# A change to a kernel

A Trainium2 kernel in raw Bass. Each change is traced through the code before it is run; then its result is given, and at the end why.

## The inputs

From the reference program:

~~~python
D_MODEL = 1024
BATCH = 1
SEQ = 256
DEPTH = 2
CHUNK = 64
Q_BLOCK = 128
NORM_EPS = 1e-6
RWKV_HEADS = 8
RWKV_HEAD_DIM = 64
RWKV_WIDTH = RWKV_HEADS * RWKV_HEAD_DIM
DECAY_LORA = 64
ICLR_LORA = 64
GATE_LORA = 128
DECAY_SCALE = math.exp(-0.5)
LNX_EPS = 64e-5
MLA_HEADS = 8
Q_LORA = 384
KV_LORA = 256
QK_NOPE = 64
QK_ROPE = 32
V_HEAD = 64
ROPE_THETA = 10000.0
D_FF = 2816
N_EXPERTS = 8
TOP_K = 2
D_FF_EXPERT = 3584
N_DENSE = (DEPTH + 1) // 2
N_MOE = DEPTH // 2
SHIFT_SIZES = (RWKV_WIDTH, RWKV_WIDTH, RWKV_WIDTH, DECAY_LORA, ICLR_LORA, GATE_LORA)
REST_SIZES = (Q_LORA, KV_LORA, QK_ROPE, D_MODEL, D_MODEL)
SHIFT_WIDTH = sum(SHIFT_SIZES)
IN_WIDTH = SHIFT_WIDTH + sum(REST_SIZES)
HEAD_DIM = 64
A_HEADS = 8
IDX_HEADS = 4
IDX_DIM = 64
TOPK_MAX = 256
B_HEADS = 4
B_VDIM = 2 * HEAD_DIM
D_A = A_HEADS * HEAD_DIM
D_B = B_HEADS * B_VDIM
FFN_HIDDEN = -(-8 * D_MODEL // (3 * 256)) * 256
EPS = 1e-6
DENSE_Q_BLOCK = 128
SPARSE_Q_BLOCK = 32
POS_OFFSET_MAX = 4096
def setup_inputs(seed=0):
    out = dict(first_inputs(seed))
    for name, value in second_inputs(seed + 1).items():
        if name != "x":
            out[name + "_2"] = value
    return out
def setup_inputs(seed=0):
    import zlib
    import numpy as np
    out = dict(_drawn_inputs(seed))
    spreads = {}
    factors = {'a0': 3.275,
     'k_k': 4.222,
     'lnx_g': 3.534,
     'lnx_b': 4.752,
     'q_norm': 7.506,
     'kv_norm': 3.501,
     'router_b': 3.096,
     'a_q_norm_2': 8.0,
     'a_k_norm_2': 8.0,
     'idx_k_norm_2': 3.684,
     'b_q_norm_2': 4.416,
     'b_k_norm_2': 4.991,
     'b_subln_2': 3.488}
    for name, (base, spread) in spreads.items():
        noise = np.random.default_rng([zlib.crc32(name.encode()), seed]).standard_normal(out[name].shape)
        drawn = base * np.exp(spread * noise) if base else spread * noise
        out[name] = __import__('jax').numpy.asarray(drawn.astype(out[name].dtype))
    for name, factor in factors.items():
        out[name] = (out[name] * factor).astype(out[name].dtype)
    return out
~~~

## The kernel

This version passes the check below. Parts that the changes do not touch are left out, as marked.

~~~python
import math
from contextlib import ExitStack
import numpy as np
import concourse.bass as bass
import concourse.mybir as mybir
F32 = mybir.dt.float32
I32 = mybir.dt.int32
ALU = mybir.AluOpType
ACT = mybir.ActivationFunctionType
AX = mybir.AxisListType
P = 128
T = 256
TT = T // P
D = 1024
KD = D // P
# ... lines 16 to 22 left out
SHIFT_M = 14
SHIFT_W = SHIFT_M * P
FF = 2816
FF_E = 3584
EXPERTS = 8
FW = 256
SLOTS = 6
NB = 4
# ... lines 31 to 37 left out
STRIP = 32
# ... lines 39 to 47 left out
LATE = NS * STRIP - 3 * STRIP
FE = 512
CHUNKS_E = FF_E // FE
WIDE = 5
WAYS = 512
# ... lines 53 to 103 left out
    def put(name, a, rows=slice(0, P)):
# ... lines 105 to 145 left out
class Turns:
    def __init__(self, n):
        self.n, self.pos, self.done, self.per = n, 0, [0] * n, 0
    def next(self):
        b = self.pos % self.n
        self.pos += 1
        k = self.done[b]
        self.done[b] += 1
        return b, k, self.per
    def start(self, per):
        self.pos = -(-self.pos // self.n) * self.n
        self.before, self.per = list(self.done), per
# ... lines 158 to 160 left out
        self.done = [b + trips * (d - b) for b, d in zip(self.before, self.done)]
def build(nc, A, out):
    ctx = ExitStack()
    with ctx:
        def sb(name, shape, dt=F32):
            return ctx.enter_context(nc.sbuf_tensor(name, shape, dt))
        def sem(name):
            return ctx.enter_context(nc.semaphore(name))
        ring = sb("ring", [P, SLOTS, 2048])
# ... lines 170 to 176 left out
        sh = sb("sh", [P, SHIFT_M, T])
# ... lines 178 to 193 left out
        bank = [ctx.enter_context(nc.psum_tensor(f"bank{i}", [P, 512], F32)) for i in range(NB)]
        accum = ctx.enter_context(nc.psum_tensor("accum", [P, KD, T], F32))
        area = [b[:, :] for b in bank] + [accum[:, 2 * i:2 * i + 2, :].rearrange("p j t -> p (j t)") for i in range(4)]
        ring_loaded = [sem(f"ring_loaded{i}") for i in range(SLOTS)]
# ... lines 198 to 200 left out
        dve_step, act_step = sem("dve_step"), sem("act_step")
        silu_ready = sem("silu_ready")
        acc_full = sem("acc_full")
# ... lines 204 to 212 left out
        h_ready = sem("h_ready")
# ... lines 214 to 244 left out
        x_squared, squares_added = sem("x_squared"), sem("squares_added")
        state_ready = sem("state_ready")
        tanh_w = sem("tanh_w")
        up_in = sem("up_in")
        vectors_in, vectors_first = sem("vectors_in"), sem("vectors_first")
        vectors_zeroed = sem("vectors_zeroed")
# ... lines 251 to 256 stand in the diff
            sent[name] = sent.get(name, 0) + 1
            return 1
        def counts_of(who):
# ... lines 260 to 262 left out
            def next_of(name, per=1):
                k = heard[who, name] = heard.get((who, name), 0) + per
                return k
            def read_out(key):
                b, k, per = used_banks[key]
                return drained[b], count(k + 1, per)
            def full(key):
                b, k, per = used_banks[key]
                return filled[b], count(k + 1, per)
            def stepped():
                steps[0] += 1
                return steps[0]
            return reg, count, next_of, read_out, full, stepped
        def psum_of(key):
            return area[used_banks[key][0]]
        def reader_of(key):
            return drained[used_banks[key][0]]
        W4 = w4[:, :]
        def slot4(i, n=1):
            return W4[:, i * 1024:(i + n) * 1024]
        def tiles(i, n):
            return W4[:, i * 1024:i * 1024 + n * T].rearrange("p (j t) -> p j t", t=T)
        def chunk_heads(i):
            return slot4(i)[:, 0:512].rearrange("p (h t) -> p h t", t=64)
        def c(name, lo=0, hi=None):
# ... lines 288 to 317 left out
        Z4, T4, Loff = [chunk_heads(2), chunk_heads(15)], [chunk_heads(3), chunk_heads(14)], [chunk_heads(6), chunk_heads(1)]
# ... lines 319 to 324 left out
        bon = tiles(19, 4)
        yT, ysq = tiles(14, 4), tiles(15, 4)
        sq = h
        MV = sh[:, 0:4, :].rearrange("p (a b) t -> p a (b t)", a=TT)
        U = sh[:, 4:8, :].rearrange("p (a b) t -> p a (b t)", a=TT)
        sqk, rsk, sqa, rsy = tiles(16, 4), tiles(17, 4), tiles(0, 5), tiles(18, 4)
        rs = tiles(2, 8)
        mrg1 = tiles(12, 8)
        qraw, qsin, qrot, krot = tiles(0, 8), tiles(2, 8), tiles(4, 8), tiles(6, 8)
        mvn = slot4(8).rearrange("p (a n) -> p a n", a=TT)
        sm1, pb1, pT1 = (slot4(i)[:, 0:768].rearrange("p (b n) -> p b n", b=2) for i in (9, 10, 1))
        oT1 = tiles(15, 4)
        tmp1 = tiles(16, 4)
# ... lines 338 to 343 stand in the diff
        wide = [ring[:, 2 * i:2 * i + 2, :].rearrange("p a n -> p (a n)") for i in range(3)] + \
            [W4[:, wide_at + 4096 * i:wide_at + 4096 * (i + 1)] for i in range(2)]
        h_nat = sg[:, 0:8, :].rearrange("p (a k) t -> p a (k t)", a=TT)
        pick_in = sh[:, 0:6, :].rearrange("p j t -> p (j t)").rearrange("p (a s) -> p a s", a=TT)
        pick_out = sh[:, 6:12, :]
# ... lines 349 to 354 left out
        def hidT(j, lo, hi):
            return h[:, 2 * j:2 * j + 2, :].rearrange("p m t -> p (m t)")[:, lo:hi] if j < 4 else \
# ... lines 357 to 380 left out
        keys, ranks, ids, key_of, left, most, more, need = (words(8) for _ in range(8))
        upto, before, base, nth_at, nth_rank = (words(8) for _ in range(5))
# ... lines 383 to 403 left out
        def _(pe):
            reg, count, next_of, read_out, full, stepped = counts_of("pe")
            banks, beside, slots = Turns(NB), ([3], [0] * 4), Turns(SLOTS)
            release, wide_release = [], []
            def mm(o, lhsT, rhs, start=True, stop=True, last=False, skip=False):
                ins = nc.tensor.matmul(o, lhsT, rhs, start=start, stop=stop, skip_group_check=skip)
                if wide_release and not last:
                    ins.then_inc(wide_used[wide_release.pop(0)], 1)
                elif release and not last:
                    ins.then_inc(ring_used[release.pop(0)], 1)
                return ins
# ... lines 415 to 430 left out
            def take_at(key, b):
                if b >= NB:
                    k = beside[1][b - NB]
                    beside[1][b - NB] += 1
                else:
                    k = banks.done[b]
                    banks.done[b] += 1
                used_banks[key] = b, k, 0
                if k:
                    pe.wait_ge(drained[b], k)
                return area[b], filled[b]
            def piece(kc, n=None):
                s, k, per = slots.next()
                n = n or 2048 // kc
                pe.wait_ge(ring_loaded[s], count(k + 1, per) * 16)
                return s, (lambda k0, lo, hi: ring[:, s, k0 * n + lo:k0 * n + hi])
# ... lines 447 to 450 left out
            def sumsq(tag, groups, src=sq, take=take):
                pe.wait_ge(squared, next_of("squared"))
                for g, js in enumerate(groups):
                    t, f = take(tag + (g,))
                    contract(t[:, 0:T], len(js), lambda k: ones[:, :], lambda k: src[:, js[k], :]).then_inc(f, 1)
            def sums(tag, mat, n, src, take=take):
# ... lines 457 to 476 left out
            def attention(tag, q_of, k_of, v_of, rows, take_scores, beside=None, first=None):
# ... lines 478 to 497 left out
                for hd in range(n):
# ... lines 499 to 512 left out
                    mm(t[rows(hd), P:T], v_of(hd, 1), pT[:, hd % 2, T:T + P], False, True, last=True,
                       skip=True).then_inc(f, 1)
# ... lines 515 to 524 left out
            def first_norm_sums(tag):
                place = []
                def pair(p):
                    if p == 0:
                        place.extend(take(tag + (0,)))
                    t, f = place
                    pe.wait_ge(x_squared, next_of("x_squared"))
                    for k in (2 * p, 2 * p + 1):
                        ins = mm(t[:, 0:T], ones[:, :], sq[:, k, :], k == 0, k == KD - 1, last=k == KD - 1)
                    if p == 3:
                        ins.then_inc(f, 1)
# ... lines 536 to 551 left out
            def norm_sums(tag, take=take, single=False):
                def pair(p):
                    if p < 3:
                        return
                    t, f = zeroed_columns(tag + (0,), take)
                    one_ = ones[:, 0:1]
                    if single:
                        pe.wait_ge(squares_added, next_of("squares_added"))
                        column_sums(t, 0, sq, one_)
                        pe.wait_ge(x_squared, next_of("x_squared", 4))
                        column_sums(t, 6, sq, one_)
                        pe.wait_ge(x_squared, next_of("x_squared"))
                    else:
                        pe.wait_ge(squares_added, next_of("squares_added"))
                        column_sums(t, 0, sq, one_)
                        column_sums(t, 1, sq, one_)
                        pe.wait_ge(x_squared, next_of("x_squared", 3))
                        column_sums(t, 4, sq, one_)
                        column_sums(t, 5, sq, one_)
                        pe.wait_ge(x_squared, next_of("x_squared"))
                        column_sums(t, 6, sq, one_)
                        pe.wait_ge(x_squared, next_of("x_squared"))
                    column_sums(t, 7, sq, one_, True).then_inc(f, 1)
                    norm_rows(tag, 2, take)
                    keep_busy(4 if tag[0] in ("n1", "n2") else 2)
                return pair
            def two_norm_sums():
                def pair(p):
                    if p < 3:
                        return
                    (t0, f0), (t1, f1) = zeroed_columns(("nf", 0)), zeroed_columns(("m1", 0, 0))
                    keep_busy(8)
                    pe.wait_ge(squares_added, next_of("squares_added"))
                    for k, squares in ((0, 6), (6, 2), (7, 2)):
                        pe.wait_ge(x_squared, next_of("x_squared", squares))
                        column_sums(t1, k, sq, c("eps", 0, 1))
                        ins = column_sums(t1, k, sqg, ones[:, 0:1], k == 7)
                    ins.then_inc(f1, 1)
                    for k in (0, 6, 7):
                        ins = column_sums(t0, k, sq, ones[:, 0:1], k == 7)
                    ins.then_inc(f0, 1)
                    norm_rows(("m1", 0), 2)
                    norm_rows(("nf",), 6)
                return pair
            def normed_h(k):
                pe.wait_ge(h_ready, next_of("h_ready"))
                return h[:, k, :]
            def project_tile(tag, kt, src, at, held):
# ... lines 600 to 604 left out
                contract(t[:, 0:T], kt, lambda k: w(k, m * P, m * P + P), lambda k: src[:, k, :]).then_inc(f, 1)
                if m == 16 // kt - 1:
                    release.append(s)
            def project(tag, kt, src, pair=None, parts=None):
                def part(at, k):
                    if parts and at == 0:
                        pe.wait_ge(parts, next_of("merged"))
                    return src[:, k, :]
                n = 2048 // kt
                for q in range(D // n):
                    s, w = piece(kt)
                    for m in range(n // P):
                        at = q * (n // P) + m
                        t, f = take(tag + (at,))
                        contract(t[:, 0:T], kt, lambda k: w(k, m * P, m * P + P), lambda k: part(at, k)).then_inc(f, 1)
# ... lines 620 to 624 left out
            def ffn_up(key, first):
                s1, w1 = piece(8)
                s3, w3 = piece(8)
                for m in range(2):
                    t, f = take(key + (m,))
                    for half, w in ((0, w1), (1, w3)):
                        for k in range(KD):
                            moving = normed_h(k) if first and m == half == 0 else h[:, k, :]
                            ins = mm(t[:, half * T:half * T + T], w(k, m * P, m * P + P), moving,
                                     k == 0, k == KD - 1, last=(half == 1 and k == KD - 1))
                    ins.then_inc(f, 1)
                release.extend([s1, s3])
            def ffn_down(key, b, opens=False):
                s2, w2 = piece(2)
# ... lines 639 to 644 left out
            def ffn_last(key, b, pair):
                s2, w2 = piece(2)
                for k in range(2):
                    pe.wait_ge(*read_out(key + (k,)))
                for m in range(KD):
# ... lines 650 to 652 left out
                    if m % 2:
                        ins.then_inc(acc_full, one("acc_full"))
# ... lines 655 to 668 left out
            def folded_columns():
                pe.wait_ge(*read_out(("mods",)))
                t, f = take(("mod_columns",))
                for w in range(2):
                    for m in range(2):
                        ins = mm(t[:, 24 * w + 12 * m:24 * w + 12 * m + 12], mods_rows[:, w * T + m * P:w * T + (m + 1) * P],
                                 c("pick_q"), last=True, skip=True)
                ins.then_inc(f, 1)
            def ffn(key, rows, pair):
                n, mods = FF // FW, key == ("ffn", 0)
                for i in range(n):
                    ffn_up(key + (i,), i == 0)
                    if mods and i == n - 1:
                        fold_mods()
                    if i == 0:
                        pe.wait_ge(*read_out(rows))
                    else:
                        ffn_down(key + (i - 1,), (i - 1) % 2, i == 1)
# ... lines 687 to 692 stand in the diff
                for m in range(4):
                    ins = nc.tensor.transpose(t[:, m * P:(m + 1) * P], hid_e[:, j, m * P:(m + 1) * P], ident)
                ins.then_inc(f, 1)
            def turn_picks(n):
                t, f = take_at(("picks", n), 4 + n % 2)
# ... lines 698 to 707 left out
            def experts(norm):
# ... lines 709 to 750 left out
                def weights(n, s):
                    w = wide[n % WIDE]
                    r, q = STRIPS[s]
                    if r is not None:
                        return w[:, r * WAYS:(r + 1) * WAYS]
                    if q < NJ:
                        return w[:, bass.ds(way[q] * WAYS, WAYS)]
                    return copies[n % 2][:, q - SPARE, :]
                for n, (kind, i, k) in enumerate(PIECES):
                    first, last = (k == 0, k == KD - 1) if kind != "d" else (True, True)
# ... lines 761 to 828 left out
            first = first_norm_sums(("n1", 0))
# ... lines 830 to 841 left out
            for l in range(2):
                rest_at, mods_at, held = [0], [0], [None]
                def rest_tile():
# ... lines 845 to 850 left out
                    lo, M, at = tile
# ... lines 852 to 1092 left out
                pe.wait_ge(x_ready, next_of("x_ready", 5))
            for l in range(2):
# ... lines 1095 to 1119 left out
                def gate_tiles(tag, hd):
                    for m in GATES_AT[tag][hd + 1]:
# ... lines 1122 to 1125 left out
                        lo = m % 2 * P
                        contract(t[:, 0:T], KD, lambda k: w(k, lo, lo + P), lambda k: h[:, k, :]).then_inc(f, 1)
# ... lines 1128 to 1132 left out
                    gate_tiles("A", hd)
# ... lines 1134 to 1186 left out
                          lambda hd, kt: avn[:, kt, hd * 64:hd * 64 + 64], side, take_beside, beside_a)
                pe.wait_ge(ysub, next_of("ysub"))
                project(("ub", l), 4, oB2)
# ... lines 1190 to 1196 stand in the diff
                pe.wait_ge(x_ready, next_of("x_ready", 2))
                for a in range(TT):
                    t, f = take(("out", a, g))
# ... lines 1200 to 1203 left out
        def _(act):
            reg, count, next_of, read_out, full, stepped = counts_of("act")
            def fn(o, i, f, **kw):
                return nc.scalar.activation(o, i, f, **kw)
            def square_pair(p):
                fn(sq[:, 2 * p:2 * p + 2, :], x[:, 2 * p:2 * p + 2, :], ACT.Square).then_inc(x_squared, one("x_squared"))
# ... lines 1210 to 1235 left out
            def table_of_roots():
                fn(ncol[:, 9:10], ones[:, 0:1], ACT.Sqrt)
            def projected_squares(name, l):
# ... lines 1239 to 1243 left out
                for k in (6, 7):
                    act.wait_ge(*read_out((name, l, k)))
                    fn(sq[:, k, :], x[:, k, :], ACT.Square).then_inc(x_squared, one("x_squared"))
            def x_squares():
                table_of_roots()
                for p in range(3):
                    act.wait_ge(x_ready, next_of("x_ready"))
                    square_pair(p)
                for k in (6, 7):
                    act.wait_ge(x_ready, next_of("x_ready"))
                    fn(sq[:, k, :], x[:, k, :], ACT.Square).then_inc(x_squared, one("x_squared"))
            def shift_h(shifts):
                for j in range(KD):
                    act.wait_ge(scaled_h, next_of("scaled_h"))
                    fn(h[:, j, :], h[:, j, :], ACT.Identity, bias=shifts[:, j:j + 1]).then_inc(h_ready, one("h_ready"))
# ... lines 1259 to 1306 left out
            def gated_hidden(key, n):
                begun = 0
                for i in range(n):
                    for m in range(2):
                        act.wait_ge(*full(key + (i, m)))
                        t = psum_of(key + (i, m))
                        fn(sil[:, (2 * i + m) % 4, :], t[:, 0:T], ACT.Silu).then_inc(silu_ready, 1)
                        if key == ("ffn", 0):
                            used = mods_until(i - 1, 1) if m == 0 else mods_until(i, 0)
                            for at in range(begun, min(24, used + 3)):
                                begin_mod(at)
# ... lines 1318 to 1323 stand in the diff
            def mod_copy(l, i):
                act.wait_ge(mod_summed, next_of("mod_summed"))
                fn(mod_rows[l, i], accum[:, mod_at[l, i], :], ACT.Copy).then_inc(mod_copied, one("mod_copied"))
# ... lines 1327 to 1329 left out
            for b, name in enumerate(("positions", "positions_2")):
# ... lines 1331 to 1333 left out
            fn(cpad[:, 0:KD, 11], psum_of(("c",))[:, 0:KD], ACT.Silu).then_inc(reader_of(("c",)), 1)
            act.wait_ge(*read_out(("c",)))
            fn(small[:, 123:124], cpad[:, 0, 11:12], ACT.Copy).then_inc(silu_c, one("silu_c"))
            for l in range(2):
# ... lines 1338 to 1347 left out
                if l == 0:
# ... lines 1349 to 1353 left out
                    fn(small[:, 127:128], rope[:, 3, 0:1], ACT.Copy).then_inc(sines, one("sines"))
# ... lines 1355 to 1380 left out
                for i, m in enumerate([at for _, _, ms in B1_PIECES for _, _, at in ms]):
# ... lines 1382 to 1384 left out
                    if i == 2:
                        act.wait_ge(shifted, next_of("shifted"))
                        fn(sh[0:64, 12, :], sh[0:64, 12, :], ACT.Tanh).then_inc(tanh_w, one("tanh_w"))
                        fn(sh[:, 13, :], sh[:, 13, :], ACT.Sigmoid).then_inc(sig_g, one("sig_g"))
                    elif i == 4:
                        lora()
                    elif i == 6:
# ... lines 1392 to 1394 left out
                        fn(sqk[:, :, :], kk[:, :, :], ACT.Square).then_inc(squared, one("squared"))
# ... lines 1396 to 1404 left out
                def copy_out(key, dst):
                    act.wait_ge(*full(key))
                    fn(dst, psum_of(key)[:, 0:512], ACT.Copy).then_inc(reader_of(key), 1)
# ... lines 1408 to 1465 left out
                for hd in range(8):
                    half = slice(64 * (hd % 2), 64 * (hd % 2) + 64)
# ... lines 1468 to 1528 left out
            for p in range(3):
                act.wait_ge(x_ready, next_of("x_ready"))
                square_pair(p)
                fn(sqg[:, 2 * p:2 * p + 2, :], xg[:, 2 * p:2 * p + 2, :], ACT.Square).then_inc(x_squared, one("x_squared"))
            for k in (6, 7):
                act.wait_ge(x_ready, next_of("x_ready"))
                fn(sq[:, k, :], x[:, k, :], ACT.Square).then_inc(x_squared, one("x_squared"))
                fn(sqg[:, k, :], xg[:, k, :], ACT.Square).then_inc(x_squared, one("x_squared"))
            column_roots(("m1", 0, 0), 0, 2)
            column_roots(("nf", 0), 4)
            for l in range(2):
                if l:
                    column_roots(("m1", l, 0), 0)
                def head_squares(i):
                    g, n = HN_GROUPS[i]
                    fn(sq2[:, 0:n, :], qk[:, g:g + n, :], ACT.Square).then_inc(squared, one("squared"))
# ... lines 1545 to 1600 left out
                for _, n, kind in B2_PIECES:
# ... lines 1602 to 1623 left out
                    else:
                        for m in range(2):
                            act.wait_ge(*full(("tr", l, kind + m)))
                            nc.scalar.activation(qk[:, kind + m, :], psum_of(("tr", l, kind + m))[:, 0:T], ACT.Copy
# ... lines 1628 to 1633 left out
                act.wait_ge(*read_out(("B", l, "o", 2)))
                act.wait_ge(*read_out(("B", l, "o", 3)))
                fn(sq2[:, :, :], oB2[:, :, :], ACT.Square).then_inc(squared, one("squared"))
# ... lines 1637 to 1645 stand in the diff
                    act.wait_ge(*full(("out", a, g)))
                    nc.scalar.activation(h[:, 2 * (2 * a + g):2 * (2 * a + g) + 2, :].rearrange("p j t -> p (j t)"), psum_of(("out", a, g))[:, 0:512], ACT.Copy
                                         ).then_inc(reader_of(("out", a, g)), 1)
# ... lines 1649 to 1654 left out
        def _(dve):
            reg, count, next_of, read_out, full, stepped = counts_of("dve")
            gates = Turns(1)
            V = nc.vector
            def tt(o, a, b, op):
                return V.tensor_tensor(o, a, b, op)
# ... lines 1661 to 1664 left out
            MUL, ADD, SUB = ALU.mult, ALU.add, ALU.subtract
# ... lines 1666 to 1673 left out
            def rows_of(key):
                rows = key[:-1] + ("rows",)
                dve.wait_ge(*full(rows))
                return psum_of(rows)[:, 0:T]
            def rows_read(key):
                rows = key[:-1] + ("rows",)
                at = 8 if key[0] != "nf" else 10
                V.tensor_copy(ncol[:, at:at + 1], psum_of(rows)[:, 0:1]).then_inc(reader_of(rows), 1)
            def full_norm(key, dst, gains, done, name, first=False):
# ... lines 1683 to 1687 left out
                for j in range(KD):
                    stt(dst[:, j, :], x[:, j, :], gains[:, j:j + 1], by, MUL, MUL).then_inc(done, one(name))
                if not first:
                    rows_read(key)
            def add_squares(p, both=False, more=1, until=2):
                tiles = [sq, sqg] if both else [sq]
                if p == 0 or p > until:
                    return
                dve.wait_ge(x_squared, next_of("x_squared", len(tiles) * (2 if p == 1 else 1)))
# ... lines 1697 to 1708 left out
                    next_of("x_squared", more * len(tiles))
# ... lines 1710 to 1771 left out
            def pick(s, m, k, gt_, eq_, cum_, st):
# ... lines 1773 to 1781 left out
                V.tensor_tensor_scan(cum_, c("reset")[:, 1:2].to_broadcast([P, n]), eq_, 0.0, MUL, ADD).then_inc(dve_step, 1)
# ... lines 1783 to 1789 left out
            def part_of_mod(n):
                b = n % 3
                dve.wait_ge(mod_loaded[b], (n // 3 + 1) * 16)
                for k in range(KD):
                    w, by, to = mod_in[b][:, k * T:(k + 1) * T], cpad[:, k, 11:12], mod_part[:, n, :]
# ... lines 1795 to 1808 left out
            def gated_hidden(key, n):
                parts = 0
                for i in range(n):
                    for m in range(2):
# ... lines 1813 to 1815 left out
                        _, k, per = gates.next()
                        dve.wait_ge(silu_ready, count(k + 1, per))
                        tt(hid[:, i % 2, m, :], t[:, T:2 * T], sil[:, b, :], MUL).then_inc(reader_of(key + (i, m)), 1)
                        if key == ("ffn", 0):
                            for at in range(parts, mods_until(i, m)):
                                part_of_mod(at)
# ... lines 1822 to 1827 stand in the diff
                    t, y = psum_of(("ed", i, k, j)), y_of(j)[:, k % 2 * 512:(k % 2 + 1) * 512]
                    if i or k > 1:
                        dve.wait_ge(*read_out(("ed", i, k - 2, j) if k > 1 else ("ed", i - 1, k + 6, j)))
# ... lines 1831 to 1837 left out
            def twice(ap):
                return ap.unsqueeze(1).to_broadcast([P, TT] + list(ap.shape[1:]))
# ... lines 1840 to 1848 left out
            def on_picks(a, static, dyn, own, op):
                shape = [P, NSTAT // 3, 3, STRIP]
                dst = static_slots(pick_in[:, a, :]).rearrange("p j (c i) -> p j c i", i=STRIP)
                rows = dst if own else c("row").unsqueeze(1).unsqueeze(1).to_broadcast(shape)
                first = tt(dst, rows, static[:, a, :].rearrange("p (j c) -> p j c", c=3).unsqueeze(3).to_broadcast(shape), op
# ... lines 1854 to 1856 left out
                dst = first_slots(pick_in[:, a, :])
                tt(dst, dst if own else over(c("row"), NJ), each(dyn[:, a, 0:NJ], STRIP), op)
                dst = pick_in[:, a, LATE:].rearrange("p (s i) -> p s i", i=STRIP)
                return tt(dst, dst if own else over(c("row"), 3), each(dyn[:, a, NJ:NDYN], STRIP), op)
            def route():
                index = c("index")
                ts(unpicked, picked, -UNSEL, UNSEL + 1.0, MUL, ADD).then_inc(selected, one("selected"))
                dve.wait_ge(selected, sent["selected"])
# ... lines 1865 to 1887 left out
                dve.wait_ge(grouped, sent["grouped"])
# ... lines 1889 to 1933 left out
            dve.wait_ge(cpad_zeroed, sent["cpad_zeroed"])
# ... lines 1935 to 2254 left out
            for l in range(2):
                if l:
                    full_norm(("m1", l, 0), h, col2(l, "attn_norm", 0, 8), h_ready, "h_ready")
                else:
# ... lines 2259 to 2261 left out
                    for j in range(KD):
                        stt(h[:, j, :], xg[:, j, :], col2(0, "attn_norm", j), by, MUL, MUL
                            ).then_inc(h_ready, one("h_ready"))
# ... lines 2265 to 2272 left out
                    for b in range(2):
                        tt(small[:, 8 + b:9 + b], small[:, 5 + 2 * b:6 + 2 * b], small[:, 4 + 2 * b:5 + 2 * b], SUB).then_inc(dve_step, 1)
# ... lines 2275 to 2277 left out
                def selection_scores(lo, hi, a):
                    s = sc[:, lo:hi]
                    ts(s, rl[:, 0, lo:hi], iwt[:, a, 0:1]).then_inc(dve_step, 1)
                    dve.wait_ge(dve_step, stepped())
                    for hd in range(1, 4):
                        stt(s, rl[:, hd, lo:hi], iwt[:, a, hd:hd + 1], s, MUL, ADD).then_inc(dve_step, 1)
                        dve.wait_ge(dve_step, stepped())
                    tt(s, s, c("causal", lo, hi), ADD).then_inc(dve_step, 1)
                    dve.wait_ge(dve_step, stepped())
                    V.tensor_copy(wk[:, lo:hi], s).then_inc(dve_step, 1)
                    dve.wait_ge(dve_step, stepped())
                m8 = small[:, 48:56]
                def selection_rounds(lo, hi, first, last):
                    for r in range(first, last):
                        V.max(m8, wk[:, lo:hi]).then_inc(dve_step, 1)
                        dve.wait_ge(dve_step, stepped())
                        if r < K_SEL // 8 - 1:
                            V.match_replace(wk[:, lo:hi], m8, wk[:, lo:hi], GONE).then_inc(dve_step, 1)
# ... lines 2296 to 2316 left out
                for part, (g, n) in enumerate(HN_GROUPS):
# ... lines 2318 to 2324 left out
                    dve.wait_ge(headscaled, sent["headscaled"])
# ... lines 2326 to 2366 left out
                for m in range(KD):
                    dve.wait_ge(*full(("wo2", l, m)))
                    t = psum_of(("wo2", l, m))
                    tt(x[:, m, :], t[:, 0:T], x[:, m, :], ADD).then_inc(reader_of(("wo2", l, m)), 1)
                    if m in (4, 6):
# ... lines 2372 to 2384 stand in the diff
            reg, count, next_of, read_out, full, stepped = counts_of("sp")
            slots, wide_until = Turns(SLOTS), {}
            def load(src, kc, n):
                s, k, per = slots.next()
                if k or per:
                    sp_.wait_ge(ring_used[s], k + reg[0] * per if per else k)
                if s in wide_until:
                    sp_.wait_ge(wide_used[s // 2], wide_until.pop(s))
                sp_.dma_start(ring[:, s, 0:kc * n].rearrange("p (c n) -> p c n", c=kc), src).then_inc(ring_loaded[s], 16)
            def rows(w):
                return w.rearrange("(c p) n -> p c n", p=P)
            def matrix(w, kt):
                n = 2048 // kt
                for q in range(D // n):
                    load(rows(w)[:, :, q * n:(q + 1) * n], kt, n)
            def modulation(l, i, first=0, last=12):
                for q in range(first, last):
                    load(rows(A["ada_w"][l, i])[:, :, q * 256:(q + 1) * 256], 8, 256)
            def ffn_pieces(n, w1, w3, w2):
                def down(q):
                    load(w2[q * FW:(q + 1) * FW, :].rearrange("(c p) n -> p c n", p=P), 2, D)
                for q in range(n):
                    load(rows(w1)[:, :, q * FW:(q + 1) * FW], 8, FW)
                    load(rows(w3)[:, :, q * FW:(q + 1) * FW], 8, FW)
                    if q:
                        down(q - 1)
# ... lines 2411 to 2416 stand in the diff
                for i, (at, n, _) in enumerate(B1_PIECES):
                    if l == 0 and i == 3:
                        modulation(0, 0, MOD_NOW)
                    load(rows(A["w_in"][l])[:, :, at:at + n], 8, n)
                tile, mods = 0, 0
                for what in FILL_ALL:
                    if what == "R":
                        if tile % 2 == 0:
                            at, n, _ = B1_REST[tile // 2]
                            load(rows(A["w_in"][l])[:, :, at:at + n], 8, n)
# ... lines 2427 to 2438 left out
                else:
                    sp_.wait_ge(ids_ready, next_of("ids_ready"))
                    for n, (kind, i, k) in enumerate(PIECES):
# ... lines 2442 to 2444 left out
                        if n < SLOTS // 2:
                            for half in (2 * n, 2 * n + 1):
                                sp_.wait_ge(ring_used[half], slots.done[half])
# ... lines 2448 to 2451 left out
                        for r in range(EXPERTS):
                            if kind == "d":
                                row = i * FE + k // 2 * P
                                for to, col in ((n - 1) % WIDE, 0), (n % WIDE, WAYS):
                                    src = A["moe_w2"][0, bass.ds(expert[r], 1), row:row + P, col:col + WAYS]
                                    sp_.dma_start(wide[to][:, r * WAYS:(r + 1) * WAYS], src.rearrange("o p n -> p (o n)")
                                                  ).then_inc(wide_loaded[to], 16)
                            else:
                                to = n % WIDE
                                src = A["moe_w1" if kind == "g" else "moe_w3"][0, bass.ds(expert[r], 1), k * P:(k + 1) * P, i * FE:(i + 1) * FE]
                                sp_.dma_start(wide[to][:, r * WAYS:(r + 1) * WAYS], src.rearrange("o p n -> p (o n)")
                                              ).then_inc(wide_loaded[to], 16)
                    for half in range(SLOTS):
                        wide_until[half] = -(-(len(PIECES) - half // 2) // WIDE)
            for l in range(2):
                for at, n, kind in B2_PIECES:
                    load(rows(A["w_in_2"][l])[:, :, at:at + n], 8, n)
                matrix(A["w_up_b_2"][l], 4)
# ... lines 2470 to 2476 stand in the diff
                r = src.shape[0] if len(src.shape) == 2 else 1
                pool.dma_start(vrow[row:row + r, v, col:col + n],
                               src if len(src.shape) == 2 else src.unsqueeze(0)
# ... lines 2480 to 2498 left out
            for l in range(2):
                if l:
                    b, k, _ = used_banks["g", 0, 3]
# ... lines 2502 to 2521 left out
            for l in range(2):
                for part, (g, n) in enumerate(HN_GROUPS):
                    pool.wait_ge(headscaled, len(HN_GROUPS) * l + part + 1)
# ... lines 2525 to 2537 left out
def kernel(**inputs):
# ... lines 2539 to 2543 left out
    arrays, A = {}, {}
    for name in _INS + ["consts"]:
        a = constants() if name == "consts" else _np.ascontiguousarray(inputs[name])
        arrays[f"in_{name}_dram"] = a
        A[name] = nc.dram_tensor(f"in_{name}_dram", a.shape, _mybir.dt.from_np(a.dtype), kind="ExternalInput").ap()
# ... lines 2549 to 2552 left out
~~~

## The check

Each version is built for the chip and then run in the instruction-level simulator with its race detector on. The run must end, and the outputs must be finite and agree with the reference within bounds. A version can fail by a data race, a semaphore race, a deadlock, NaN or inf, wrong values, a read of memory that it has not written, or a refusal by the build. The simulator fills memory that was never written with NaN and refuses most reads of bytes that still belong to an earlier tile.

## Change 1, to the kernel above

~~~diff
--- before.py
+++ after.py
@@ -251,6 +251,8 @@
         x_in = sem("x_in")
         x_ready = sem("x_ready")
         yg_ready = sem("yg_ready")
+        weight_sums_ready, weight_sums_used = sem("weight_sums_ready"), sem("weight_sums_used")
+        token_sums_ready, first_copied = sem("token_sums_ready"), sem("first_copied")
         ysub = sem("ysub")
         sent, heard, used_banks = {}, {}, {}
         def one(name):
@@ -338,6 +340,31 @@
         kpe = tiles(17, 4)
         hid = tiles(0, 4).rearrange("p (b m) t -> p b m t", b=2)
         sil = tiles(1, 4)
+        FT = FF // P
+        hidden = tiles(0, FT)
+        hidden_sums = W4[:, FT * T:2 * FT * T]
+        h_sums = W4[:, 2 * FT * T:2 * FT * T + 2048].rearrange("p (i k t) -> p i k t", i=4, t=P)
+        sums_at = 2 * FT * T + 2048
+        weight_sums = [W4[:, sums_at + 2048 * b:sums_at + 2048 * (b + 1)] for b in range(2)]
+        parts_at = sums_at + 4096
+        parts = [W4[:, parts_at + 1024 * b:parts_at + 1024 * (b + 1)].rearrange("p (i t) -> p i t", t=P) for b in range(3)]
+        DOWN_PARTS = [(0, 4), (8, 4), (16, 3)]
+        UP_UNITS, DOWN_UNITS = 2 * (FF // FW - 1), D // FW
+        UNIT_PIECES = UP_UNITS + DOWN_UNITS * len(DOWN_PARTS)
+        def hidden_sums_of(j):
+            k0, half = DOWN_PARTS[j]
+            return hidden_sums[:, k0 * T:k0 * T + 4 * half * P].rearrange("p (i k t) -> p i k t", i=4, t=P)
+        def halves_of_tokens(src, half):
+            lo, hi = src[:, 0:half, :], src[:, half:2 * half, :]
+            return lo[:, :, 0:P], lo[:, :, P:T], hi[:, :, 0:P], hi[:, :, P:T]
+        def weight_sums_of(n, half):
+            return weight_sums[n % 2][:, 0:4 * half * P].rearrange("p (i k t) -> p i k t", i=4, t=P)
+        def unit_of_piece(n):
+            if n < UP_UNITS:
+                return n, 0, True
+            unit, part = divmod(n - UP_UNITS, len(DOWN_PARTS))
+            return UP_UNITS + unit, part, part == len(DOWN_PARTS) - 1
+        weights_at = {}
         hgT = W4[:, 0:KD * SLOTS_E].rearrange("p (k s) -> p k s", k=KD)
         y_at = KD * SLOTS_E
         wide_at = y_at + NJ * D
@@ -687,6 +714,53 @@
                 if mods:
                     folded_columns()
                 ffn_last(key + (n - 1,), (n - 1) % 2, pair)
+            def seven_products(key, parts_of, unit):
+                (a, full_a), (b, full_b) = take_at(key + ("a",), 2 * (unit % 4)), (None, None)
+                for part, (n, half, src, sums, ready) in enumerate(parts_of):
+                    first, final = part == 0, part == len(parts_of) - 1
+                    s, w = piece(2 * half, FW)
+                    weights_at[key[0:2] + (n,)] = s, slots.done[s] * 16
+                    for name, count_ in ready:
+                        pe.wait_ge(name, count_)
+                    B11, B12, B21, B22 = halves_of_tokens(src, half)
+                    W = weight_sums_of(n, half)
+                    def product(o, left, right, opens, done=None):
+                        for k in range(half):
+                            ins = mm(o, left(k), right[:, k, :], opens and first and k == 0, final and k == half - 1,
+                                     last=done is not None and k == half - 1, skip=True)
+                        if done is not None:
+                            ins.then_inc(done, 1)
+                    A11, A12, A22 = (lambda k: w(k, 0, P)), (lambda k: w(half + k, 0, P)), (lambda k: w(half + k, P, FW))
+                    S1, S2, S3, S4 = ((lambda k, i=i: W[:, i, k, :]) for i in range(4))
+                    T1, T2, T3, T4 = (sums[:, i] for i in range(4))
+                    product(a[:, 0:P], A11, B11, True)
+                    product(a[:, P:2 * P], A12, B21, False)
+                    pe.wait_ge(weight_sums_ready, next_of("weight_sums_ready"))
+                    product(a[:, 2 * P:3 * P], S2, T2, False)
+                    product(a[:, 3 * P:4 * P], S1, T1, False, full_a if final else None)
+                    if first:
+                        b, full_b = take_at(key + ("b",), 2 * (unit % 4) + 1)
+                    product(b[:, 0:P], S3, T3, True)
+                    one("weight_sums_used")
+                    product(b[:, P:2 * P], S4, B22, False, weight_sums_used)
+                    product(b[:, 2 * P:3 * P], A22, T4, False, full_b if final else None)
+                    release.append(s)
+            def fast_ffn(key, rows, pair):
+                ffn_up(key + (0,), True)
+                pe.wait_ge(*read_out(rows))
+                summed = next_of("token_sums_ready", 1 + len(DOWN_PARTS)) - len(DOWN_PARTS)
+                for n in range(UP_UNITS):
+                    ready = [(token_sums_ready, summed)] if n == 0 else []
+                    seven_products(key + ("unit", n), [(n, KD // 2, h[:, :, :], h_sums, ready)], n)
+                for g in range(DOWN_UNITS):
+                    parts_of = []
+                    for j, (k0, half) in enumerate(DOWN_PARTS):
+                        ready = [(token_sums_ready, summed + j + 1)] if g == 0 else []
+                        parts_of.append((UP_UNITS + g * len(DOWN_PARTS) + j, half, hidden[:, k0:k0 + 2 * half, :],
+                                         hidden_sums_of(j), ready))
+                    seven_products(key + ("unit", UP_UNITS + g), parts_of, UP_UNITS + g)
+                if pair:
+                    pair(3)
             def turn_hidden(i, j):
                 pe.wait_ge(*read_out(("eu", i, j)))
                 t, f = take_at(("eht", i, j), 4 + j % 2)
@@ -1190,7 +1264,7 @@
                 pe.wait_ge(*read_out(("A", l, "o", 7)))
                 project(("ua", l), 4, oA2)
                 project(("wo2", l), 8, mrg2, norm_sums(("m2", l), take_beside, True), merged)
-                ffn(("ffn2", l), ("m2", l, "rows"), norm_sums(("m1", 1)) if l == 0 else None)
+                fast_ffn(("ffn2", l), ("m2", l, "rows"), norm_sums(("m1", 1)) if l == 0 else None)
                 if l == 0:
                     pe.wait_ge(x_ready, next_of("x_ready", 5))
             for g in range(2):
@@ -1318,6 +1392,25 @@
                             begun = max(begun, min(24, used + 3))
             def ffn(key):
                 gated_hidden(key, FF // FW)
+            def fast_ffn(key, squares):
+                for m in range(2):
+                    act.wait_ge(*full(key + (0, m)))
+                    fn(sh[:, m, :], psum_of(key + (0, m))[:, 0:T], ACT.Silu).then_inc(silu_ready, 1)
+                for n in range(UP_UNITS + DOWN_UNITS):
+                    unit, to = key + ("unit", n), parts[n % 3]
+                    if squares and n > UP_UNITS:
+                        if n == UP_UNITS + 1:
+                            table_of_roots()
+                        act.wait_ge(x_ready, next_of("x_ready"))
+                        square_pair(n - UP_UNITS - 1)
+                    act.wait_ge(*full(unit + ("a",)))
+                    fn(to[:, 7, :], psum_of(unit + ("a",))[:, 0:P], ACT.Copy).then_inc(first_copied, one("first_copied"))
+                    if n < UP_UNITS and n % 2 == 0:
+                        act.wait_ge(*read_out(unit + ("b",)))
+                        fn(to[:, 0:4, :], to[:, 0:4, :], ACT.Silu).then_inc(silu_ready, 1)
+                for k in (6, 7) if squares else ():
+                    act.wait_ge(x_ready, next_of("x_ready"))
+                    fn(sq[:, k, :], x[:, k, :], ACT.Square).then_inc(x_squared, one("x_squared"))
             def copy_folded():
                 act.wait_ge(*full(("mods",)))
                 fn(mods_rows, psum_of(("mods",)), ACT.Copy).then_inc(reader_of(("mods",)), 1)
@@ -1637,9 +1730,7 @@
                 attention(("A", l), beside_a)
                 projected_squares("wo2", l)
                 column_roots(("m2", l, 0), 0)
-                ffn(("ffn2", l))
-                if l == 0:
-                    x_squares()
+                fast_ffn(("ffn2", l), l == 0)
             next_of("x_ready", 4)
             for g in range(2):
                 for a in range(TT):
@@ -1822,6 +1913,113 @@
                             parts = mods_until(i, m)
             def ffn(key):
                 gated_hidden(key, FF // FW)
+            def token_sums(dst, src, half):
+                B11, B12, B21, B22 = halves_of_tokens(src, half)
+                tt(dst[:, 0], B12, B11, SUB).then_inc(dve_step, 1)
+                first = stepped()
+                tt(dst[:, 2], B22, B12, SUB)
+                dve.wait_ge(dve_step, first)
+                tt(dst[:, 1], B22, dst[:, 0], SUB).then_inc(dve_step, 1)
+                dve.wait_ge(dve_step, stepped())
+                tt(dst[:, 3], B21, dst[:, 1], SUB).then_inc(token_sums_ready, one("token_sums_ready"))
+            def fast_ffn(key, add_to_x):
+                loaded = {}
+                def weights(n):
+                    _, part, _ = unit_of_piece(n)
+                    half = KD // 2 if n < UP_UNITS else DOWN_PARTS[part][1]
+                    s, until = weights_at[key + (n,)]
+                    w = ring[:, s, 0:2 * half * FW].rearrange("p (k n) -> p k n", n=FW)
+                    A11, A12 = w[:, 0:half, 0:P], w[:, half:2 * half, 0:P]
+                    A21, A22 = w[:, 0:half, P:FW], w[:, half:2 * half, P:FW]
+                    return A11, A12, A21, A22, weight_sums_of(n, half), ring_loaded[s], until
+                def first_sum(n):
+                    A11, A12, A21, A22, S, arrived, until = weights(n)
+                    dve.wait_ge(arrived, until)
+                    if n > 1:
+                        dve.wait_ge(weight_sums_used, next_of("weight_sums_used"))
+                    tt(S[:, 0], A21, A22, ADD).then_inc(dve_step, 1)
+                    loaded[n] = stepped()
+                def middle_sums(n):
+                    A11, A12, A21, A22, S, _, _ = weights(n)
+                    tt(S[:, 2], A11, A21, SUB)
+                    dve.wait_ge(dve_step, loaded[n])
+                    tt(S[:, 1], S[:, 0], A11, SUB).then_inc(dve_step, 1)
+                    loaded[n] = stepped()
+                def last_sum(n):
+                    A11, A12, A21, A22, S, _, _ = weights(n)
+                    dve.wait_ge(dve_step, loaded[n])
+                    tt(S[:, 3], A12, S[:, 1], SUB).then_inc(weight_sums_ready, one("weight_sums_ready"))
+                def from_first_bank(u):
+                    unit, to = key + ("unit", u), parts[u % 3]
+                    bank_a = psum_of(unit + ("a",)).rearrange("p (i t) -> p i t", t=P)
+                    dve.wait_ge(first_copied, next_of("first_copied"))
+                    tt(to[:, 0:6:5, :], to[:, 7:8, :].to_broadcast([P, 2, P]), bank_a[:, 1:3, :], ADD).then_inc(dve_step, 1)
+                    dve.wait_ge(dve_step, stepped())
+                    tt(to[:, 4, :], to[:, 5, :], bank_a[:, 3, :], ADD).then_inc(reader_of(unit + ("a",)), 1)
+                def seventh_product(u):
+                    unit, to = key + ("unit", u), parts[u % 3]
+                    bank_b = psum_of(unit + ("b",))
+                    dve.wait_ge(*read_out(unit + ("a",)))
+                    dve.wait_ge(*full(unit + ("b",)))
+                    tt(to[:, 3:7:3, :], to[:, 4:6, :], bank_b[:, 0:P].unsqueeze(1).to_broadcast([P, 2, P]), ADD).then_inc(dve_step, 1)
+                    loaded["seventh"] = stepped()
+                def other_quarters(u):
+                    unit, to = key + ("unit", u), parts[u % 3]
+                    dve.wait_ge(dve_step, loaded["seventh"])
+                    tt(to[:, 1:3, :], to[:, 4:7:2, :], psum_of(unit + ("b",))[:, P:3 * P].rearrange("p (i t) -> p i t", t=P),
+                       ADD).then_inc(reader_of(unit + ("b",)), 1)
+                def gated(u):
+                    _, k, _ = gates.next()
+                    dve.wait_ge(*read_out(key + ("unit", u, "b")))
+                    dve.wait_ge(silu_ready, k + 1)
+                    q = (u + 1) // 2
+                    ins = tt(hidden[:, 2 * q:2 * q + 2, :].rearrange("p j t -> p (j t)"),
+                             parts[(u - 1) % 3][:, 0:4, :].rearrange("p i t -> p (i t)"),
+                             parts[u % 3][:, 0:4, :].rearrange("p i t -> p (i t)"), MUL)
+                    for j, (k0, half) in enumerate(DOWN_PARTS):
+                        if 2 * q + 2 == k0 + 2 * half:
+                            ins.then_inc(dve_step, 1)
+                            dve.wait_ge(dve_step, stepped())
+                            token_sums(hidden_sums_of(j), hidden[:, k0:k0 + 2 * half, :], half)
+                def finished(u):
+                    if u < UP_UNITS:
+                        if u % 2:
+                            gated(u)
+                    else:
+                        dve.wait_ge(*read_out(key + ("unit", u, "b")))
+                        add_to_x(u - UP_UNITS, parts[u % 3])
+                token_sums(h_sums, h[:, :, :], KD // 2)
+                first_sum(0)
+                middle_sums(0)
+                last_sum(0)
+                for m in range(2):
+                    dve.wait_ge(*full(key + (0, m)))
+                    _, k, _ = gates.next()
+                    dve.wait_ge(silu_ready, k + 1)
+                    tt(hidden[:, m, :], psum_of(key + (0, m))[:, T:2 * T], sh[:, m, :], MUL).then_inc(reader_of(key + (0, m)), 1)
+                before = None
+                for n in range(UNIT_PIECES):
+                    u, _, final = unit_of_piece(n)
+                    more = n + 1 < UNIT_PIECES
+                    if before is not None:
+                        seventh_product(before)
+                    if more:
+                        first_sum(n + 1)
+                    if before is not None:
+                        other_quarters(before)
+                    if more:
+                        middle_sums(n + 1)
+                    if final:
+                        from_first_bank(u)
+                    if more:
+                        last_sum(n + 1)
+                    if before is not None:
+                        finished(before)
+                    before = u if final else None
+                seventh_product(before)
+                other_quarters(before)
+                finished(before)
+                next_of("weight_sums_used", 2)
             def add_y(i, k):
                 for j in range(NJ):
                     dve.wait_ge(*full(("ed", i, k, j)))
@@ -2372,13 +2570,16 @@
                         add_squares(m // 2 - 1, more=2)
                 dve.wait_ge(*read_out(("wo2", l, 7)))
                 full_norm(("m2", l, 0), h, col2(l, "ffn_norm", 0, 8), h_ready, "h_ready")
-                ffn(("ffn2", l))
-                for lo, hi in ((0, 2), (2, 4), (4, 6), (6, 7), (7, 8)) if l == 0 else ((0, 2), (2, 4), (4, 6), (6, 8)):
-                    if lo != 7:
-                        dve.wait_ge(acc_full, next_of("acc_full"))
-                    tt(x[:, lo:hi, :], x[:, lo:hi, :], accum[:, lo:hi, :], ADD).then_inc(x_ready, one("x_ready"))
-                    if l == 0 and hi == 6:
+                dve.wait_ge(h_ready, sent["h_ready"])
+                def add_to_x(g, quarters):
+                    for lo, n in ((0, 1), (1, 1)) if (l, g) == (0, 3) else ((0, 2),):
+                        m = 2 * g + lo
+                        new = quarters[:, 2 * lo:2 * lo + 2 * n, :].rearrange("p i t -> p (i t)")
+                        old = x[:, m:m + n, :].rearrange("p j t -> p (j t)")
+                        tt(old, old, new, ADD).then_inc(x_ready, one("x_ready"))
+                    if (l, g) == (0, 2):
                         add_squares(1, until=1)
+                fast_ffn(("ffn2", l), add_to_x)
                 dve.wait_ge(x_ready, sent["x_ready"])
         @block.sync
         def _(sp_):
@@ -2411,6 +2612,13 @@
                 down(n - 1)
             def ffn(w1, w3, w2):
                 ffn_pieces(FF // FW, w1, w3, w2)
+            def fast_ffn(w1, w3, w2):
+                for q in range(FF // FW):
+                    load(rows(w1)[:, :, q * FW:(q + 1) * FW], KD, FW)
+                    load(rows(w3)[:, :, q * FW:(q + 1) * FW], KD, FW)
+                for g in range(DOWN_UNITS):
+                    for k0, half in DOWN_PARTS:
+                        load(rows(w2)[:, k0:k0 + 2 * half, g * FW:(g + 1) * FW], 2 * half, FW)
             for l in range(2):
                 if l == 0:
                     modulation(0, 0, 0, MOD_NOW)
@@ -2470,7 +2678,7 @@
                 matrix(A["w_up_a_2"][l], 4)
                 matrix(A["w_out_2"][l], 8)
                 w = A["w_ffn_in_2"][l]
-                ffn(w[:, 0:FF], w[:, FF:2 * FF], A["w_ffn_out_2"][l])
+                fast_ffn(w[:, 0:FF], w[:, FF:2 * FF], A["w_ffn_out_2"][l])
         @block.gpsimd
         def _(pool):
             def vector_in(v, row, src, n=P, col=0):
~~~

### Trace

1. The diff, in order.
- Four semaphores are added.
- New W4 views: `hidden`, `hidden_sums`, `h_sums`, two `weight_sums`, three `parts`; plus unit arithmetic.
- PE gains `seven_products` and `fast_ffn` over eight PSUM banks, and calls them for `ffn2`.
- ACT gains `fast_ffn` (writes `sh[:, 0:2]`, `parts` slot 7, in-place Silu, squares) and calls it.
- DVE gains token sums, weight sums, recombination and `add_to_x`; its `acc_full` waits go.
- SP loads all w1/w3 pairs, then w2 by column group.

2. Sizes. FT = 22, so `hidden` is 0..5632, `hidden_sums` ..11264, `h_sums` ..13312, `weight_sums` ..17408, `parts` ..20480. `bon = tiles(19, 4)` ends at 19·1024+1024 = 20480, so W4 reaches that far. DOWN_PARTS gives 8+8+6 = 22 tiles. The last sums view runs 4096 to 5632, exactly the end. The ring piece for half 3 is 6·256 = 1536 words of 2048. The views fit.

3. Algebra. S0=A21+A22, S1=S0−A11, S2=A11−A21, S3=A12−S1. T0=B12−B11, T1=B22−T0, T2=B22−B12, T3=B21−T1. Bank a holds P1=A11B11, P2=A12B21, S1·T1 and S0·T0; bank b holds S2·T2, S3·B22 and A22·T3. DVE: slots 0 and 5 = P1+P2 and P1+S1T1; slot 4 = slot 5+S0T0; slots 3 and 6 add S2T2 to slots 4 and 5; slots 1 and 2 = slot 4+S3B22 and slot 6+A22T3. That is Winograd's form with the sign of T3 absorbed, and slots 0..3 are C11, C12, C21, C22. `0:6:5`, `3:7:3` and `4:7:2` each name two slots. Values are right.

4. PSUM bits. Does a start in one quarter harm another? Start is `opens and first and k == 0`, true once per bank for its first product. The Trainium skill's PSUM page says this clears the whole bank's bits, after which unflagged matmuls overwrite once and then add. The other quarters therefore open correctly, and parts 1 and 2 of a down unit accumulate. No later start falls in the group.

5. Bank reuse. Unit n takes banks 2(n%4) and +1; `take_at` waits `drained[b]` at its running count. Bank a is read by ACT (slot 7) and DVE. Could both read at once? DVE waits `first_copied` before reading and drains the bank with its second read. Bank b is read only by DVE, after `full`. In the first pair, DVE waits `silu_ready` after ACT's read. The collision suspicion is closed by `dve.wait_ge(first_copied, next_of("first_copied"))`.

6. Weight sums. Piece 0: `last_sum` raises `weight_sums_ready` to 1; PE waits 1. S[:, 2] has no increment, but it precedes S[:, 1] and S[:, 3] on DVE's strict FIFO; no later DVE op reads it. PE reads it after the final sum's completion. `first_sum(2)` waits `weight_sums_used` ≥ 1, raised by the last matmul on S4 of piece 0, after the other sum products; PE matmuls complete in order. Piece 31 waits 30; the closing `next_of(..., 2)` gives 32 = 20+12 pieces. Layer 1 starts consistently.

7. Ring. DVE waits `ring_loaded[s]` at `slots.done[s] * 16`, which equals PE's k+1 outside a trip loop. PE puts `s` in `release` after the piece; the increment rides on a later matmul. PE passed `weight_sums_ready`, so DVE's reads of that slot are finished too. `last=True` falls only on matmuls with `done`, so no release lands on one. SP's order w1, w3 for 11 pairs, then 4×3 pieces, matches PE.

8. DVE read after write. Slot 5 is waited by `stepped()`, slot 4 by `read_out(a)`, slot 6 by `loaded["seventh"]`, slots 1 and 2 by `read_out(b)`. Every `dve_step` increment has one `stepped()`. ACT's Silu waits `read_out(b)`, and DVE had already waited for slots 0 and 3.

9. Are three `parts` enough? At iteration u+1, `from_first_bank(u+1)` precedes `gated(u)`, which reads u−1 and u: three distinct buffers. ACT's copy for u+2 touches only slot 7 of buffer u−1. Unit 23 in layer 1 reuses slot 7 of unit 20 with no direct wait. `full(a)` of 23 follows weight sums issued after DVE waited on its read of slot 7 in unit 20, so the chain orders it.

10. Deadlock. PE piece 0 needs token sum 1 and weight sum 1, both made before DVE waits for the first pair. ACT at unit 0 waits bank b drained; DVE does that in iteration 1 before it waits `first_copied` of unit 1. Middle: iteration 6 runs `gated(5)` (q=3), making token sum j=0. q=7 and q=10 make the others. `gated(19)` runs in iteration 20, while PE needs its sum only at piece 22. Layer 1's base is 8−3 = 5, as required.

11. Counts at the end. Layer 0: `x_ready` rises 3+2 = 5; ACT consumes 3 in the loop and 2 after, and PE skips 5. Layer 1 raises 4, matching `next_of("x_ready", 4)`. `add_squares(1, until=1)` at g=2 needs two squared pairs: ACT makes them at n=21 and n=22 from units 20 and 21, already finished. `x_squared` totals 5 against PE's 3+1+1. Silus: 2+10, gates 2+10.

12. `sq = h`: does a square overwrite h while PE reads it? The first square waits for x from unit 20, after PE's up units. DVE's own reads of `h` follow `dve.wait_ge(h_ready, sent["h_ready"])`. Closed.

13. Operands: each DVE add has at most one PSUM input, all start at partition 0, and flattened views are contiguous. Left out: the total of semaphores, `keep_busy`'s target, and whether any W4 or `sh` data must live from layer 0 to layer 1 of the second model. Printed attention and projection buffers are consumed before `wo2` finishes.

14. Weighing: no fault follows from the printed lines. The riskiest new access is DVE's read of bank a beside ACT's, closed by the `first_copied` wait; next is the rewrite of `weight_sums`, closed by `weight_sums_used`. The forecast is a pass, with the remaining doubt on unseen residents of W4.

Verdict before the run: it passes the check (chance of passing: 80 in 100).

### Result

The version passed the check. It also gave the right result on a Trainium2 chip.

## Why change 1 passed

A near version failed with a data race:

~~~text
PsumBankConflict: PSUM bank conflict (core 0): DVE READ(bank1) and the earlier PE WRITE(bank1) both use PSUM bank 1, partitions 0-31, and nothing orders them: the earlier instruction is PE instruction #8786 and engine DVE is only synchronized with PE instructions through #8778.
Prior Instruction I-11102 :  PE Matmult out=[dt.float32@bank1_set+384:[[512, 128], [1, 128]]] in=[dt.float32@w4_set+13184:[[20480, 128], [1, 128]], dt.float32@ring_set+8064:[[12288, 128], [1, 128]]] start_tensor_calc=False stop_tensor_calc=True tile_size=(128, 128) tile_position=(0, 0)  update:S[filled1]++1
[cut]
~~~

From that version to this one (the hunks that bear on the fault; 7 others are left out):

~~~diff
--- before.py
+++ after.py
@@ -737,14 +737,12 @@
                     product(a[:, P:2 * P], A12, B21, False)
                     pe.wait_ge(weight_sums_ready, next_of("weight_sums_ready"))
-                    product(a[:, 2 * P:3 * P], S2, T2, False, full_a if final else None)
+                    product(a[:, 2 * P:3 * P], S2, T2, False)
+                    product(a[:, 3 * P:4 * P], S1, T1, False, full_a if final else None)
                     if first:
                         b, full_b = take_at(key + ("b",), 2 * (unit % 4) + 1)
-                    product(b[:, 0:P], S1, T1, True)
-                    if final:
-                        one("fifth_ready")
-                    product(b[:, P:2 * P], S3, T3, False, fifth_ready if final else None)
+                    product(b[:, 0:P], S3, T3, True)
                     one("weight_sums_used")
-                    product(b[:, 2 * P:3 * P], S4, B22, False, weight_sums_used)
-                    product(b[:, 3 * P:4 * P], A22, T4, False, full_b if final else None)
+                    product(b[:, P:2 * P], S4, B22, False, weight_sums_used)
+                    product(b[:, 2 * P:3 * P], A22, T4, False, full_b if final else None)
                     release.append(s)
             def fast_ffn(key, rows, pair):
@@ -1946,25 +1950,22 @@
                     dve.wait_ge(dve_step, loaded[n])
                     tt(S[:, 3], A12, S[:, 1], SUB).then_inc(weight_sums_ready, one("weight_sums_ready"))
-                def second_product(u):
+                def from_first_bank(u):
                     unit, to = key + ("unit", u), parts[u % 3]
+                    bank_a = psum_of(unit + ("a",)).rearrange("p (i t) -> p i t", t=P)
                     dve.wait_ge(first_copied, next_of("first_copied"))
-                    tt(to[:, 0:8:4, :], to[:, 7:8, :].to_broadcast([P, 2, P]),
-                       psum_of(unit + ("a",))[:, P:3 * P].rearrange("p (i t) -> p i t", t=P), ADD
-                       ).then_inc(reader_of(unit + ("a",)), 1)
-                def fifth_product(u):
+                    tt(to[:, 0:6:5, :], to[:, 7:8, :].to_broadcast([P, 2, P]), bank_a[:, 1:3, :], ADD).then_inc(dve_step, 1)
+                    dve.wait_ge(dve_step, stepped())
+                    tt(to[:, 4, :], to[:, 5, :], bank_a[:, 3, :], ADD).then_inc(reader_of(unit + ("a",)), 1)
+                def seventh_product(u):
                     unit, to = key + ("unit", u), parts[u % 3]
+                    bank_b = psum_of(unit + ("b",))
                     dve.wait_ge(*read_out(unit + ("a",)))
-                    dve.wait_ge(fifth_ready, next_of("fifth_ready"))
-                    tt(to[:, 5:7, :], to[:, 4:5, :].to_broadcast([P, 2, P]),
-                       psum_of(unit + ("b",))[:, 0:2 * P].rearrange("p (i t) -> p i t", t=P), ADD).then_inc(dve_step, 1)
-                    loaded["fifth"] = stepped()
-                def fourth_quarter(u):
-                    unit, to = key + ("unit", u), parts[u % 3]
-                    dve.wait_ge(dve_step, loaded["fifth"])
-                    tt(to[:, 3, :], to[:, 6, :], psum_of(unit + ("b",))[:, 0:P], ADD)
+                    dve.wait_ge(*full(unit + ("b",)))
+                    tt(to[:, 3:7:3, :], to[:, 4:6, :], bank_b[:, 0:P].unsqueeze(1).to_broadcast([P, 2, P]), ADD).then_inc(dve_step, 1)
+                    loaded["seventh"] = stepped()
                 def other_quarters(u):
                     unit, to = key + ("unit", u), parts[u % 3]
-                    dve.wait_ge(*full(unit + ("b",)))
-                    tt(to[:, 1:3, :], to[:, 5:7, :], psum_of(unit + ("b",))[:, 2 * P:4 * P].rearrange("p (i t) -> p i t", t=P),
+                    dve.wait_ge(dve_step, loaded["seventh"])
+                    tt(to[:, 1:3, :], to[:, 4:7:2, :], psum_of(unit + ("b",))[:, P:3 * P].rearrange("p (i t) -> p i t", t=P),
                        ADD).then_inc(reader_of(unit + ("b",)), 1)
                 def gated(u):
~~~

The easiest place to break was the second bank of each unit, where PE is still writing later quarters when DVE wants the first. `seventh_product` begins its bank b work with `dve.wait_ge(*full(unit + ("b",)))`. `full_b` is raised only by the last matmul of `product(b[:, 2 * P:3 * P], A22, T4, ...)`, so no matmul of that unit remains in the bank.

The near version read `psum_of(unit + ("b",))[:, 0:2 * P]` after `fifth_ready`, which `product(b[:, P:2 * P], S3, T3, ...)` raised. The S4 and A22 products followed, four matmuls each. The message fits: DVE is synchronised through #8778 and the write is #8786, eight later. Its offsets fit too: bank1+384 is column `3 * P`, w4+13184 is 11264+1536+384, the last T4 block, and the update is `filled1`. The DVE reader is not named; the read in `fifth_product` fits, since it touches bank b after `fifth_ready` and before DVE waits for `full`.

The columns were disjoint. The deciding rule is in both the message and the Trainium skill's PSUM page: two engines on one bank and quadrant need ordering, whatever the address. This version moves S1·T1 to bank a, where its last matmul raises `full_a`, and reads bank b only when full. ACT and DVE on bank a are ordered by `first_copied`.

The trace in hindsight. The forecast was right. Step 5 decided it: "Bank b is read only by DVE, after `full`" is the near version's fault, closed, though the line was not quoted. Step 14 ranked the ACT and DVE reads of bank a as riskiest instead; that access is ordered as claimed.

The recount found no count or ordering false. One wording in step 11 is loose: PE does not skip the five `x_ready` increments, it waits for them with `pe.wait_ge(x_ready, next_of("x_ready", 5))`. It gives W4 ending at 20480, which the message's w4 stride confirms, 32 pieces, `weight_sums_used` 30 then 32, token-sum base 5 in layer 1, and `x_ready` 5 then 4.

Step 7's zero trip term and step 13's semaphore total, `keep_busy` target and other W4 or `sh` residents rested on left-out lines. The run settles these for this version: it built, raced nowhere and gave right values, on the chip as well.

To carry over. When a change lets an engine read a PSUM bank that PE fills with several products, check that the awaited semaphore rides on the last matmul into that bank, not merely on the last one into the columns read, or that PE waits for the read before its later matmuls into that bank.
